# A change to a kernel

A Trainium2 kernel in Tile. Each change is traced through the code before it is run; then its result is given, and at the end why.

## The inputs

From the reference program:

~~~python
D_MODEL = 1024
BATCH = 1
SEQ = 2048
DEPTH = 1
GRID_W = 64
CTX_LEN = 256
FOURIER_WIDTH = D_MODEL // 4
FOURIER_GROUPS = 4
FOURIER_GROUP_DIM = FOURIER_WIDTH // FOURIER_GROUPS
RET_WIDTH = D_MODEL - FOURIER_WIDTH
RET_HEADS = 6
RET_V_DIM = RET_WIDTH // RET_HEADS
RET_QK_DIM = RET_V_DIM // 2
RET_QK_WIDTH = RET_HEADS * RET_QK_DIM
RET_CHUNK = 128
ROPE_BASE = 10000.0
D_FF = -(-8 * D_MODEL // (3 * 256)) * 256
PROJ_WIDTH = FOURIER_WIDTH + 2 * RET_QK_WIDTH + 2 * RET_WIDTH
LN_EPS = 1e-6
DEEPNORM_ALPHA = (2.0 * DEPTH) ** 0.25
DEEPNORM_BETA = (8.0 * DEPTH) ** -0.25
kernel_name = "hymba_fnet_retnet_deepnorm_dit"
F32 = jnp.float32
_first_inputs = setup_inputs
_narrow_inputs = setup_inputs
~~~

The reference program's inputs, by name, type and shape:

~~~text
x: float32 [1, 2048, 1024]
c: float32 [1, 1024]
ctx: float32 [1, 256, 1024]
c_ctx: float32 [1024]
w_mod: float32 [1, 1024, 6144]
b_mod: float32 [1, 6144]
w_in: float32 [1, 1024, 2560]
w_out: float32 [1, 1024, 1024]
decay_fwd: float32 [1, 6]
decay_bwd: float32 [1, 6]
ln1_g: float32 [1, 1024]
ln1_b: float32 [1, 1024]
w_ffn_gate: float32 [1, 1024, 2816]
w_ffn_up: float32 [1, 1024, 2816]
w_ffn_down: float32 [1, 2816, 1024]
ln2_g: float32 [1, 1024]
ln2_b: float32 [1, 1024]
~~~

## The kernel

This version passes the check below. Parts that the changes do not touch are left out, as marked.

~~~python
from contextlib import ExitStack
import numpy as np
import concourse.bass as bass
import concourse.tile as tile
from concourse import bass_utils, mybir
from concourse._compat import with_exitstack
F32 = mybir.dt.float32
F16 = mybir.dt.float16
AF = mybir.ActivationFunctionType
ALU = mybir.AluOpType
PSUM = bass.MemoryType.PSUM
P = 128
D = 1024
KT = D // P
SEQ = 2048
CTX = 256
NT = SEQ // P
NB = 4
BT = SEQ // NB
DFF = 2816
NJ = DFF // P
FW = 256
HEADS = 6
QKW = 384
RW = 768
PAIRS = 3
EPS = 1e-6
ALPHA = 2.0**0.25
SW = 256.0
SU = 16.0
SH = 16.0
SZ = 16.0
ISU = 1.0 / (SW * SU)
def _constants():
    tok = np.arange(SEQ)
# ... lines 36 to 68 left out
def layer_kernel(ctx: ExitStack, tc: tile.TileContext, a, out):
    nc = tc.nc
    V, S, G, T, Q = nc.vector, nc.scalar, nc.gpsimd, nc.tensor, nc.sync
# ... lines 72 to 76 left out
    w_out = a["w_out"][0]
    wg_in = a["w_ffn_gate"][0]
    wu_in = a["w_ffn_up"][0]
    wd_in = a["w_ffn_down"][0]
    outv = out[0]
# ... lines 82 to 85 left out
    def mk(pool, shape, dt=F32, tag=None, bufs=1):
        return pool.tile(shape, dt, name=nm(tag), tag=tag, bufs=bufs)
    dram = ctx.enter_context(tc.tile_pool(name="dram", bufs=1, space=bass.MemoryType.DRAM))
    def dram_tile(shape, dt, s):
        return dram.tile(shape, dt, name=nm(s), tag=nm(s), bufs=1)
    cp = ctx.enter_context(tc.tile_pool(name="const", bufs=1))
    def const(shape, tag, dt=F32):
        return cp.tile(shape, dt, name=tag, tag=tag, bufs=1)
    ident = const([P, P], "ident")
    Q.dma_start(ident, a["ident"])
    ones = const([P, 1], "ones")
    V.memset(ones, 1.0)
# ... lines 98 to 103 left out
    Q.dma_start(brow, b_mod.rearrange("o (k p) -> (o k) p", p=P))
    def split(hi, lo, raw, scale=SW):
        S.activation(hi, raw, AF.Copy, scale=scale)
        V.scalar_tensor_tensor(lo, raw, scale, hi, ALU.mult, ALU.subtract)
    def mm3(o, sh, sl, mh, ml, first, last):
        T.matmul(o, sh, mh, start=first, stop=False)
        T.matmul(o, sh, ml, start=False, stop=False)
        T.matmul(o, sl, mh, start=False, stop=last)
    def stats(pool, tiles, n, eps=EPS):
        mv = mk(pool, [P, n, 2], tag="mv", bufs=2)
        for i, xt in enumerate(tiles):
            st = mk(pool, [P, 2, 6], tag="st", bufs=2)
            for hf in range(2):
                V.bn_stats(st[:, hf], xt[:, hf * 512 : hf * 512 + 512])
            V.bn_aggr(mv[:, i], st.rearrange("p a b -> p (a b)"))
        ve = mk(pool, [P, n], tag="ve", bufs=2)
        V.tensor_scalar_add(ve, mv[:, :, 1], eps)
        rstd = mk(pool, [P, n], tag="rstd", bufs=2)
        G.tensor_tensor(rstd, ve, mhalf[:, 0:n], ALU.pow)
        nmr = mk(pool, [P, n], tag="nmr", bufs=2)
        V.scalar_tensor_tensor(nmr, mv[:, :, 0], -1.0, rstd, ALU.mult, ALU.mult)
        return rstd, nmr
    es_a = ExitStack()
    pa = es_a.enter_context(tc.tile_pool(name="pa", bufs=1, space=PSUM))
    ca = es_a.enter_context(tc.tile_pool(name="consta", bufs=1))
    up = es_a.enter_context(tc.tile_pool(name="u", bufs=1))
    wp = es_a.enter_context(tc.tile_pool(name="wa", bufs=1))
    es_f = ExitStack()
    ftp = es_f.enter_context(tc.tile_pool(name="ft", bufs=1))
    es_s = ExitStack()
    sp = es_s.enter_context(tc.tile_pool(name="start", bufs=1))
    pc = mk(pa, [P, 512], tag="misc", bufs=2)
# ... lines 136 to 141 left out
    for i in range(2):
        V.tensor_scalar(bmod[:, :, :, i], pb_[:, :, i], SU, SU * i, ALU.mult, ALU.add)
    def gemv(pool, raw, v, cols, tag):
        acc = mk(pool, [P, cols], tag=tag, bufs=2)
        V.tensor_scalar_mul(acc, raw[:, 0], sil[:, v, 0:1])
        for k in range(1, KT):
            V.scalar_tensor_tensor(acc, raw[:, k], sil[:, v, k : k + 1], acc, ALU.mult, ALU.add)
        return acc
# ... lines 150 to 153 left out
    uhi = [up.tile([P, KT, BT], F16, name=f"uhi{b}", tag=f"uhi{b}", bufs=1) for b in range(NB)]
    ulo = [up.tile([P, KT, BT], F16, name=f"ulo{b}", tag=f"ulo{b}", bufs=1) for b in range(NB)]
    chi = up.tile([P, KT, CTX], F16, name="chi", tag="chi", bufs=1)
    clo = up.tile([P, KT, CTX], F16, name="clo", tag="clo", bufs=1)
    def normalise(pool, xt):
        rstd, nmr = stats(pool, [xt], 1)
        S.activation(xt, xt, AF.Identity, scale=rstd, bias=nmr)
    def u_part(pool, xs, hi, lo, s, k, tag, on_act):
        w = len(xs) * P
        pt = mk(pa, [P, 512], tag=tag, bufs=1)
        for i, xt in enumerate(xs):
# ... lines 165 to 167 left out
        if on_act:
            S.activation(u32, pt[:, :w], AF.Identity, scale=s[:, 1:2], bias=s[:, 0:1])
        else:
            V.tensor_scalar(u32, pt[:, :w], s[:, 1:2], s[:, 0:1], ALU.mult, ALU.add)
        G.tensor_tensor(lo, u32, hi, ALU.subtract)
    def w_units(tiles, tag, segs, n):
        def unit(k2):
            raw = mk(wp, [P, 2, 512], tag="raw", bufs=2)
            at = 0
            for c0, w in segs:
                Q.dma_start(raw[:, :, at : at + w], w_in[k2 * 2 * P : (k2 + 1) * 2 * P, c0 : c0 + w].rearrange("(k p) n -> p k n", p=P))
                at += w
            for i in range(2):
                t = mk(wp, [P, 2, n], F16, tag=tag, bufs=KT)
                split(t[:, 0], t[:, 1], raw[:, i, :n])
                tiles.append(t)
        return [lambda k2=k2: unit(k2) for k2 in range(KT // 2)]
    def proj(ps, hi, lo, w, k, first=0, last=KT - 1, cols=slice(None)):
        mm3(ps, hi, lo, w[:, 0, cols], w[:, 1, cols], k == first, k == last)
    def load_x(b):
        r = []
        for i in range(4):
            t = mk(sp, [P, D], tag="x", bufs=9)
            Q.dma_start(t, x_in[(b * 4 + i) * P : (b * 4 + i + 1) * P])
            r.append(t)
        return r
    xs = {b: load_x(b) for b in range(2)}
    wf = []
    for unit in w_units(wf, "wgf", [(0, FW)], FW):
        unit()
    for b in range(2):
        for t in xs[b]:
            normalise(sp, t)
    fts = [mk(ftp, [P, 16, P], tag=f"fT{j}") for j in range(2)]
    F_TAGS = (("proj", 2), ("s0", 1), ("proj", 2), ("s1", 1))
# ... lines 203 to 211 left out
        raw = mk(sp, [P, KT, 2, P], tag="wm", bufs=3)
# ... lines 213 to 233 left out
    rope = ca.tile([P, NT, P], F32, name="rope", tag="rope", bufs=1)
# ... lines 235 to 278 left out
    dT = ca.tile([P, 6, P], F32, name="dT", tag="dT", bufs=1)
# ... lines 280 to 286 left out
    fp = es_f.enter_context(tc.tile_pool(name="four", bufs=1, reuse_waits="tile"))
# ... lines 288 to 291 left out
    c1, c2, c3 = (float(np.cos(np.pi * i / 8)) for i in (1, 2, 3))
    add, sub, mul = ALU.add, ALU.subtract, ALU.mult
    def fourier(j):
# ... lines 295 to 299 left out
        ee = mk(fp, [P, 4, P], tag="fee")
        eo = mk(fp, [P, 4, P], tag="feo")
        V.tensor_tensor(ee, e[:, 0:4], e[:, 4:8], add)
        V.tensor_tensor(eo, e[:, 0:4], e[:, 4:8], sub)
        R = mk(fp, [P, 9, P], tag="fR")
        J = mk(fp, [P, 9, P], tag="fJ")
# ... lines 306 to 314 left out
        V.scalar_tensor_tensor(R[:, 2], f3[:, 2], c2, eo[:, 0], mul, add)
        V.scalar_tensor_tensor(R[:, 6], f3[:, 2], -c2, eo[:, 0], mul, add)
        V.scalar_tensor_tensor(J[:, 2], f3[:, 3], c2, eo[:, 2], mul, add)
        V.scalar_tensor_tensor(J[:, 6], f3[:, 3], c2, eo[:, 2], mul, sub)
        d = mk(fp, [P, 3, P], tag="fd")
        s = mk(fp, [P, 3, P], tag="fs")
        V.tensor_tensor(d, o[:, 1:4], o[:, 7:4:-1], sub)
        V.tensor_tensor(s, o[:, 1:4], o[:, 7:4:-1], add)
        V.scalar_tensor_tensor(q[:, 0], d[:, 1], c2, o[:, 0], mul, add)
# ... lines 324 to 342 left out
        Y = mk(fp, [P, 16, 256], tag="fY")
# ... lines 344 to 368 left out
    for j in range(2):
# ... lines 370 to 374 left out
        fourier(j)
    es_f.close()
    es_r = ExitStack()
    rt = es_r.enter_context(tc.tile_pool(name="ret", bufs=1, reuse_waits="tile"))
    rp = es_r.enter_context(tc.tile_pool(name="ret1", bufs=1, reuse_waits="tile"))
    rz = es_r.enter_context(tc.tile_pool(name="ret2", bufs=1, reuse_waits="tile"))
    q0, k0 = FW, FW + QKW
    v0, g0 = FW + 2 * QKW, FW + 2 * QKW + RW
    gate_rows = [dram_tile([1, D], F32, f"gate{i}") for i in range(2)]
    def mod_sum(c0, v):
        raw = mk(wp, [P, KT, P], tag="raw", bufs=2)
        Q.dma_start(raw, w_mod[:, c0 : c0 + P].rearrange("(k p) n -> p k n", p=P))
        return gemv(rp, raw, v, P, "macc")
    def ctx_cols(k):
        accs = [mod_sum(i * D + k * P, 1) for i in range(2)]
        pm = mk(pa, [P, 2], tag="zt", bufs=1)
        for i in range(2):
            T.matmul(pm[:, i : i + 1], accs[i], ones, start=True, stop=True)
        mod_cols(smod[1][k], pm, 0, k)
# ... lines 394 to 401 left out
        c0 = (2 + 3 * gi) * D + c * P
# ... lines 403 to 415 left out
    def keys(p, kh, vt):
        kz = mk(rp, [P, 2, 2, 64], tag="kz", bufs=2)
        V.tensor_tensor(
            kz,
            kh.rearrange("p (h o d) -> p h o d", h=2, o=1).broadcast_to([P, 2, 2, 64]),
            ze[:, 2 * p : 2 * p + 2].rearrange("p h (f o) -> p h f o", o=1).broadcast_to([P, 2, 2, 64]),
            ALU.mult,
        )
        kv = mk(pa, [P, 512], tag="misc", bufs=2)
        for h in range(2):
            T.matmul(kv[:, h * P : (h + 1) * P], kz[:, h].rearrange("p f d -> p (f d)"), vt[:, h * P : (h + 1) * P], start=True, stop=True)
        return kv
    class Pair:
# ... lines 429 to 432 left out
            self.ctx_done, self.arrived, self.scanned = False, -1, 0
        def wq_units(self):
            p = self.p
            return w_units(self.wq, "wq", [(q0 + p * P, P), (k0 + p * P, P), (v0 + p * 256, 256)], 512)
        def wg_units(self):
            return w_units(self.wg, "wgf", [(g0 + self.p * 256, 256)], 256)
        def slot(self, j):
            if j not in self.slots:
                self.slots[j] = mk(rt, [P, 256], tag=f"kvs{j}", bufs=1)
            return self.slots[j]
        def context(self):
            p, kvc = self.p, []
            for t in range(2):
                ps = mk(pa, [P, 512], tag="proj", bufs=2)
                ts_ = slice(t * P, (t + 1) * P)
                for k in range(KT):
                    proj(ps[:, 128:512], chi[:, k, ts_], clo[:, k, ts_], self.wq[k], k, cols=slice(128, 512))
                kvt = mk(rp, [P, 384], tag="ckv", bufs=1)
                S.activation(kvt, ps[:, 128:512], AF.Copy, scale=ISU)
                kvc.append(keys(p, kvt[:, 0:P], kvt[:, P:384]))
                if t == 0:
                    c0 = mk(rp, [P, 256], tag="kvc", bufs=1)
                    S.copy(c0, kvc[0][:, 0:256])
            for h in range(2):
                hs = slice(h * P, (h + 1) * P)
                gc = gch[:, 2 * p + h : 2 * p + h + 1]
                V.scalar_tensor_tensor(self.slot(0)[0:64, hs], c0[0:64, hs], gc[0:64], kvc[1][0:64, hs], ALU.mult, ALU.add)
# ... lines 460 to 539 left out
        def gate(self, t, c):
            b, tt = divmod(t, 4)
            ts_ = slice(tt * P, (tt + 1) * P)
            ps = mk(pa, [P, 512], tag="proj", bufs=2)
            for k in range(KT):
                proj(ps[:, 0:256], uhi[b][:, k, ts_], ulo[b][:, k, ts_], self.wg[k], k)
            c["sg", t] = mk(rz, [P, 256], tag="sg", bufs=8)
            S.activation(c["sg", t], ps[:, 0:256], AF.Silu, scale=ISU)
        def cross(self, two, c):
            if "z" not in c:
                c["z"] = mk(rz, [P, 4, 2, P], tag="z4", bufs=1)
            pc_ = mk(pa, [P, 2, 2, P], tag="misc", bufs=2)
            y = mk(rz, [P, 2, 2, P], tag="y", bufs=2)
            for i, t in enumerate(two):
                for h in range(2):
                    T.matmul(pc_[:, i, h], self.qxT[t][:, h], self.slots[t][:, h * P : (h + 1) * P], start=True, stop=True)
                V.tensor_tensor(y[:, i].rearrange("p h e -> p (h e)"), pc_[:, i].rearrange("p h e -> p (h e)"), self.yin[t], ALU.add)
            sq = mk(rz, [P, 4, P], tag="sq", bufs=1)
            S.activation(sq, y.rearrange("p c h e -> p (c h) e"), AF.Square)
            ss = mk(rz, [P, 4], tag="ss", bufs=2)
            V.reduce_sum(ss, sq, axis=mybir.AxisListType.X)
            V.tensor_scalar(ss, ss, 1.0 / (P * SZ * SZ), EPS / (SZ * SZ), ALU.mult, ALU.add)
            rs = mk(rz, [P, 4], tag="rs", bufs=2)
            G.tensor_tensor(rs, ss, mhalf, ALU.pow)
            for i, t in enumerate(two):
                for h in range(2):
                    i4 = i * 2 + h
                    V.scalar_tensor_tensor(c["z"][:, t % 4, h], y[:, i, h], rs[:, i4 : i4 + 1], c["sg", t][:, h * P : (h + 1) * P], ALU.mult, ALU.mult)
        def emit_z(self, b, c):
            for h in range(2):
                pz = mk(pa, [P, 4, P], tag="zt", bufs=1)
                for i in range(4):
                    T.transpose(pz[:, i], c["z"][:, i, h], ident)
                zT = mk(rz, [P, 4, 2, P], F16, tag="zT", bufs=2)
                S.copy(zT[:, :, 0], pz)
                V.tensor_tensor(zT[:, :, 1], pz, zT[:, :, 0], ALU.subtract)
                Q.dma_start(zsp[b][:, 2 + 2 * self.p + h], zT)
        def first_pass(self, side):
            prev = None
            for s in range(NT + 1):
                t = self.order[s] if s < NT else None
                quanta = self.project(t) if s < NT else iter(())
                next(quanta, None)
                next(quanta, None)
                if prev:
                    self.turn(*prev)
                next(quanta, None)
                if prev:
                    self.score(*prev)
                next(quanta, None)
                if s < NT:
                    c = {}
                    self.rotate(t, c)
                if prev:
                    self.inner(*prev)
                    self.arrived += 1
                    self.scans(2)
                prev = (t, c) if s < NT else None
                side(s)
            self.scans(NT)
        def second_pass(self, order, side):
            d = 0 if order[0] == 0 else 1
            prev = None
            for n in range(NB + 1):
                blk = order[n * 4 : n * 4 + 4]
                c = {}
                for i in range(4):
                    if blk:
                        self.gate(blk[i], c)
                    if i < 2:
                        for t in blk[2 * i : 2 * i + 2]:
                            self.scan1(d, t)
                        if prev:
                            self.cross(prev[0][2 * i : 2 * i + 2], prev[1])
                    side(n * 4 + i)
                if prev:
                    self.emit_z(prev[0][0] // 4, prev[1])
                prev = (blk, c)
    asc = list(range(NT))
    dsc = asc[::-1]
    orders = [(asc, dsc), (dsc, asc), (dsc, asc)]
    pairs = [Pair(p, orders[p][0]) for p in range(PAIRS)]
    rest = [lambda i=i, c=c: gate_row(i, c) for i in range(2) for c in range(KT)] + [lambda k=k: mod2_cols(k) for k in range(KT)]
    for unit in pairs[0].wq_units():
        unit()
    for p, pair in enumerate(pairs):
        wgu = pair.wg_units()
# ... lines 627 to 641 left out
        def side2(s):
            if s >= 2 and s % 2 == 0 and nxt:
                nxt.pop(0)()
            elif rest:
                rest.pop(0)()
        pair.first_pass(side1)
        while wgu:
            wgu.pop(0)()
        pair.second_pass(orders[p][1], side2)
    while rest:
        rest.pop(0)()
    es_r.close()
    es_a.close()
    A11, A12, S2, S3, A22, S1, S4 = range(7)
    def left(q, s):
        G.tensor_tensor(s[0], q[2], q[3], ALU.add)
        G.tensor_tensor(s[2], q[0], q[2], ALU.subtract)
        G.tensor_tensor(s[1], s[0], q[0], ALU.subtract)
        G.tensor_tensor(s[3], q[1], s[1], ALU.subtract)
        return [q[0], q[1], s[1], s[2], q[3], s[0], s[3]]
    def right(pool, q):
        t = [mk(pool, [P, 512], tag="wt", bufs=4) for _ in range(4)]
        G.tensor_tensor(t[0], q[1], q[0], ALU.subtract)
        G.tensor_tensor(t[1], q[3], t[0], ALU.subtract)
        G.tensor_tensor(t[2], q[3], q[1], ALU.subtract)
        G.tensor_tensor(t[3], q[2], t[1], ALU.subtract)
        ops = []
        for src in (q[0], q[2], t[1], t[2], t[3], t[0], q[3]):
            w = mk(pool, [P, 2, 512], F16, tag="ws", bufs=10)
            split(w[:, 0], w[:, 1], src)
            ops.append(w)
        return ops
    u2_d = dram_tile([P, 7, 4, 4, 2, P], F16, "u2")
    x1_d = [dram_tile([P, D], F32, "x1") for _ in range(NT)]
    es_c = ExitStack()
    ua = es_c.enter_context(tc.tile_pool(name="u2a", bufs=1, reuse_waits="tile"))
    u2 = [None, None]
    u2[1] = [ua.tile([P, 4, 4, 2, P], F16, name=f"u2a{o}", tag=f"u2a{o}", bufs=1) for o in range(7)]
    es_b = ExitStack()
    pb = es_b.enter_context(tc.tile_pool(name="pb", bufs=1, space=PSUM, reuse_waits="tile"))
    bl = es_b.enter_context(tc.tile_pool(name="bl", bufs=1, reuse_waits="tile"))
    bw = es_b.enter_context(tc.tile_pool(name="bw", bufs=1, reuse_waits="tile"))
    bx = es_b.enter_context(tc.tile_pool(name="bx", bufs=1, reuse_waits="tile"))
    bz = es_b.enter_context(tc.tile_pool(name="bz", bufs=1, reuse_waits="tile"))
    bs = es_b.enter_context(tc.tile_pool(name="bs", bufs=1, reuse_waits="tile"))
    bp = es_b.enter_context(tc.tile_pool(name="b", bufs=1, reuse_waits="tile"))
    def rows(pool, src, tag):
        t = mk(pool, [P, D], tag=tag)
        Q.dma_start(t, src.partition_broadcast(P))
        return t
    gt1 = rows(bp, gate_rows[0][0:1, :], "gt")
    wo = []
    for k in range(KT):
        raw = mk(bp, [P, D], tag="raw", bufs=2)
        Q.dma_start(raw, w_out[k * P : (k + 1) * P])
        V.tensor_tensor(raw, raw, gt1, ALU.mult)
        t = mk(bw, [P, 2, D], F16, tag="wo", bufs=KT)
        split(t[:, 0], t[:, 1], raw)
        wo.append(t)
    g1 = rows(bp, a["ln1_g"], "row0")
    b1 = rows(bp, a["ln1_b"], "row1")
    RS = SW * SZ
    def out_proj(t, between=None):
        b, i = divmod(t, 4)
        zt = mk(bz, [P, KT, 2, P], F16, tag="zt", bufs=4)
        Q.dma_start(zt, zsp[b][:, :, i])
        xr = mk(bx, [P, D], tag="xr", bufs=2)
        Q.dma_start(xr, x_in[t * P : (t + 1) * P])
        r = mk(bl, [P, D], tag="r", bufs=3)
        for hf in range(2):
            fs = slice(hf * 512, hf * 512 + 512)
            po = mk(pb, [P, 512], tag="po", bufs=4)
            for k in range(KT):
                mm3(po, zt[:, k, 0], zt[:, k, 1], wo[k][:, 0, fs], wo[k][:, 1, fs], k == 0, k == KT - 1)
            V.scalar_tensor_tensor(r[:, fs], xr[:, fs], ALPHA * RS, po, ALU.mult, ALU.add)
        if between:
            between()
        with tc.high_priority():
            rstd, nmr = stats(bl, [r], 1, EPS * RS * RS)
            S.activation(r, r, AF.Identity, scale=rstd, bias=nmr)
            V.tensor_tensor(r, r, g1, ALU.mult)
            V.tensor_tensor(r, r, b1, ALU.add)
            S.dma_start(x1_d[t], r)
            rstd, nmr = stats(bl, [r], 1)
            h = mk(bl, [P, D], tag="xh", bufs=4)
            S.activation(h, r, AF.Identity, scale=rstd, bias=nmr)
        return h
    def u2_part(sb, i, xh):
        q = mk(bl, [P, 4, 4, P], tag="q", bufs=1)
        for k in range(4):
            pt = mk(pb, [P, 2, 2, P], tag="tr", bufs=4)
            for c in range(2):
                for half in range(2):
                    kk = c * 4 + k
                    T.transpose(pt[:, c, half], xh[half][:, kk * P : (kk + 1) * P], ident)
            for c in range(2):
                s = smod2[c * 4 + k]
                dst = q.rearrange("p (f c) k t -> p c k f t", c=2)[:, c, k]
                if c:
                    S.activation(dst, pt[:, c], AF.Identity, scale=s[:, 1:2], bias=s[:, 0:1])
                else:
                    V.tensor_scalar(dst, pt[:, c], s[:, 1:2], s[:, 0:1], ALU.mult, ALU.add)
        sums = mk(bl, [P, 4, 4, P], tag="sums", bufs=1)
        ops = left([q[:, o] for o in range(4)], [sums[:, o] for o in range(4)])
        us = None if sb else mk(bs, [P, 7, 4, 2, P], F16, tag="us", bufs=1)
        for o, src in enumerate(ops):
            dst = u2[1][o][:, i] if sb else us[:, o]
            S.copy(dst[:, :, 0], src)
            (V if o in (2, 5) else G).tensor_tensor(dst[:, :, 1], src, dst[:, :, 0], ALU.subtract)
        if not sb:
            S.dma_start(u2_d[:, :, i], us)
    late = None
    for sb in (0, 1):
        for i in range(4):
            xh = [out_proj(sb * 8 + i)]
            xh.append(out_proj(sb * 8 + 4 + i, late))
            late = lambda a=(sb, i, xh): u2_part(*a)
    late()
    es_b.close()
    pcp = es_c.enter_context(tc.tile_pool(name="pc", bufs=1, space=PSUM, reuse_waits="tile"))
    cq = es_c.enter_context(tc.tile_pool(name="post", bufs=1, reuse_waits="tile"))
    ub = es_c.enter_context(tc.tile_pool(name="u2b", bufs=1, reuse_waits="tile"))
    cw = es_c.enter_context(tc.tile_pool(name="cw", bufs=1, reuse_waits="tile"))
    u2[0] = [None] * 7
    for o in range(6, -1, -1):
        u2[0][o] = ub.tile([P, 4, 4, 2, P], F16, name=f"u2b{o}", tag=f"u2b{o}", bufs=1)
    def weights(src, j):
        quads = []
        for c in range(4):
            raw = mk(cw, [P, 512], tag="raw", bufs=6)
            r0, c0 = (c // 2) * 512, (j + HJ * (c % 2)) * P
            Q.dma_start(raw.rearrange("p (k n) -> p k n", k=4), src[r0 : r0 + 512, c0 : c0 + P].rearrange("(k p) n -> p k n", p=P))
            quads.append(raw)
        return [t.rearrange("p s (k n) -> p s k n", k=4) for t in right(cw, quads)]
    HJ = NJ // 2
    h_d = [[dram_tile([P, HJ, 2, 512], F16, "h") for _ in range(7)] for _ in range(2)]
    wd_d = [dram_tile([P, HJ, 2, 512], F16, "wd") for _ in range(7)]
    w0 = weights(wg_in, 0)
    for o in range(7):
        Q.dma_start(u2[0][o], u2_d[:, o])
    gt2 = rows(cw, gate_rows[1][0:1, :], "gt")
    HS = SH * ISU
    for j in range(HJ):
        sg = [mk(cq, [P, 4, 512], tag="sg", bufs=2) for _ in range(2)]
        for gu, src in enumerate((wg_in, wu_in)):
            w = w0 if j == 0 and gu == 0 else weights(src, j)
            st = [{}, {}]
            def post(o, sb, ps):
                d = st[sb]
                def done(quad, src):
                    dst = sg[sb][:, quad]
                    if gu == 0:
                        V.tensor_tensor(dst, src, ps, ALU.add)
                        S.activation(dst, dst, AF.Silu, scale=ISU)
                    else:
                        c = mk(cq, [P, 512], tag="c", bufs=2)
                        V.tensor_tensor(c, src, ps, ALU.add)
                        V.scalar_tensor_tensor(dst, c, HS, dst, ALU.mult, ALU.mult)
                if o == 0:
                    d["p"] = mk(cq, [P, 512], tag="p", bufs=2)
                    S.copy(d["p"], ps)
                elif o == 1:
                    done(0, d["p"])
# ... lines 805 to 815 left out
                else:
                    done(1, d["a"])
            def prod(o, sb):
                ps = mk(pcp, [P, 512], tag="gu", bufs=8)
                pv = ps.rearrange("p (i t) -> p i t", i=4)
                for k in range(4):
                    mm3(pv, w[o][:, 0, k], w[o][:, 1, k], u2[sb][o][:, :, k, 0], u2[sb][o][:, :, k, 1], k == 0, k == 3)
                post(o, sb, ps)
# ... lines 824 to 827 left out
            else:
                for o in range(7):
                    for sb in range(2):
                        prod(o, sb)
        for sb in range(2):
            s = mk(cq, [P, 4, 512], tag="hs", bufs=1)
            ops = left([sg[sb][:, o] for o in range(4)], [s[:, o] for o in range(4)])
            for o, src in enumerate(ops):
                ht = mk(cq, [P, 2, 512], F16, tag="ht", bufs=4)
                S.copy(ht[:, 0], src)
                V.tensor_tensor(ht[:, 1], src, ht[:, 0], ALU.subtract)
                Q.dma_start(h_d[sb][o][:, j], ht)
        quads = []
        for c in range(4):
            raw = mk(cw, [P, 512], tag="raw", bufs=6)
            r0, c0 = (j + HJ * (c // 2)) * P, (c % 2) * 512
            Q.dma_start(raw, wd_in[r0 : r0 + P, c0 : c0 + 512])
            G.tensor_tensor(raw, raw, gt2[:, c0 : c0 + 512], ALU.mult)
            quads.append(raw)
        for o, t in enumerate(right(cw, quads)):
            Q.dma_start(wd_d[o][:, j], t)
    es_c.close()
    es_d = ExitStack()
    pd_ = es_d.enter_context(tc.tile_pool(name="pd", bufs=1, space=PSUM, reuse_waits="tile"))
    dq = es_d.enter_context(tc.tile_pool(name="d", bufs=1, reuse_waits="tile"))
    g2 = rows(dq, a["ln2_g"], "row0")
    b2 = rows(dq, a["ln2_b"], "row1")
    RS = SW * SH
    cuts = ((0, 4), (4, 8), (8, 11))
    def finish(t, c0, c1):
        x1 = mk(dq, [P, D], tag="x1", bufs=2)
        Q.dma_start(x1, x1_d[t])
        for hf, c in enumerate((c0, c1)):
            fs = slice(hf * 512, hf * 512 + 512)
            V.scalar_tensor_tensor(x1[:, fs], x1[:, fs], ALPHA * RS, c, ALU.mult, ALU.add)
        rstd, nmr = stats(dq, [x1], 1, EPS * RS * RS)
        S.activation(x1, x1, AF.Identity, scale=rstd, bias=nmr)
        V.tensor_tensor(x1, x1, g2, ALU.mult)
        V.tensor_tensor(x1, x1, b2, ALU.add)
        Q.dma_start(outv[t * P : (t + 1) * P], x1)
    st = [{} for _ in range(8)]
    for o in range(7):
        wt, ht = {}, {}
        for lo, hi in cuts:
            t = mk(dq, [P, hi - lo, 2, 512], F16, tag="wd", bufs=5)
            Q.dma_start(t, wd_d[o][:, lo:hi])
            for j in range(lo, hi):
                wt[j] = t[:, j - lo]
        for it in range(8):
            sb, i = divmod(it, 4)
            if i == 0:
                for lo, hi in cuts:
                    t = mk(dq, [P, hi - lo, 2, 512], F16, tag="h", bufs=8)
                    Q.dma_start(t, h_d[sb][o][:, lo:hi])
                    for j in range(lo, hi):
                        ht[j] = t[:, j - lo]
            ts_ = slice(i * P, (i + 1) * P)
            ps = mk(pd_, [P, 512], tag="pd", bufs=8)
            for j in range(HJ):
                mm3(ps, ht[j][:, 0, ts_], ht[j][:, 1, ts_], wt[j][:, 0], wt[j][:, 1], j == 0, j == HJ - 1)
            d = st[it]
            lo_t = sb * 8 + i
            if o < 4:
                nme = "pcab"[o]
                d[nme] = mk(dq, [P, 512], tag=nme, bufs=8)
                if o == 0:
                    S.copy(d[nme], ps)
                else:
                    V.tensor_tensor(d[nme], d["a" if o == 3 else "p"], ps, ALU.add)
            elif o == 4:
                V.tensor_tensor(d["p"], d["b"], ps, ALU.add)
            elif o == 5:
                V.tensor_tensor(d["b"], d["b"], ps, ALU.add)
                V.tensor_tensor(d["a"], d["a"], ps, ALU.add)
                finish(lo_t + 4, d["p"], d["b"])
            else:
                V.tensor_tensor(d["a"], d["a"], ps, ALU.add)
                finish(lo_t, d["c"], d["a"])
    es_d.close()
_INS = [
    "x", "c", "ctx", "c_ctx", "w_mod", "b_mod", "w_in", "w_out", "decay_fwd", "decay_bwd",
    "ln1_g", "ln1_b", "w_ffn_gate", "w_ffn_up", "w_ffn_down", "ln2_g", "ln2_b",
]
_OUTS = [((1, SEQ, D), "float32")]
def kernel(**inputs):
# ... lines 913 to 917 left out
    for name, v in given.items():
        arrays[f"in_{name}_dram"] = v
        args[name] = nc.dram_tensor(f"in_{name}_dram", v.shape, mybir.dt.from_np(v.dtype), kind="ExternalInput").ap()
    shape, dtype = _OUTS[0]
    out = nc.dram_tensor("out_0_dram", shape, mybir.dt.from_np(np.dtype(dtype)), kind="ExternalOutput").ap()
# ... lines 923 to 927 left out
~~~

## The check

Each version is built for the chip and then run in the instruction-level simulator with its race detector on. The run must end, and the outputs must be finite and agree with the reference within bounds. A version can fail by a data race, a semaphore race, a deadlock, NaN or inf, wrong values, a read of memory that it has not written, or a refusal by the build. The simulator fills memory that was never written with NaN and refuses most reads of bytes that still belong to an earlier tile. Tile gives a tile its slot at its first write; tiles of one tag take their slots in the order in which the code first writes them, while other ready work may be reordered; a deadlock over slots is found when the kernel is built. The race detector takes semaphore waits and drains, with what follows from them, as order. Queue order serves between TensorE's matmuls and transposes, except in the row-tile case below; on another engine it does not order a compute instruction's write after an earlier compute instruction's read, whatever the distance. It also counts as data races, when nothing orders them, two engines on one PSUM bank and 32-partition quadrant, reads included; two matmuls from different row tiles of one tiling mode into one bank and quadrant; and two Pool instructions in which different Q7 cores both read or both write the same 16 partitions, the cores being counted from each operand's start partition. A wait on an engine's compute instruction covers its earlier compute instructions. Most reads of SBUF or PSUM bytes last written under another tensor's name are refused, padding included.

## Change 1, to the kernel above

~~~diff
--- before.py
+++ after.py
@@ -91,6 +91,11 @@
     cp = ctx.enter_context(tc.tile_pool(name="const", bufs=1))
     def const(shape, tag, dt=F32):
         return cp.tile(shape, dt, name=tag, tag=tag, bufs=1)
+    wp = ctx.enter_context(tc.tile_pool(name="w", bufs=1))
+    def raw_tile(shape=(P, 2, 512), dt=F32):
+        return mk(wp, list(shape), dt, tag="raw", bufs=3)
+    def ws_tile(shape=(P, 2, 512), dt=F16):
+        return mk(wp, list(shape), dt, tag="ws", bufs=12)
     ident = const([P, P], "ident")
     Q.dma_start(ident, a["ident"])
     ones = const([P, 1], "ones")
@@ -109,12 +114,10 @@
         T.matmul(o, sh, mh, start=first, stop=False)
         T.matmul(o, sh, ml, start=False, stop=False)
         T.matmul(o, sl, mh, start=False, stop=last)
-    def stats(pool, tiles, n, eps=EPS):
+    def rstd_of(pool, sts, eps):
+        n = len(sts)
         mv = mk(pool, [P, n, 2], tag="mv", bufs=2)
-        for i, xt in enumerate(tiles):
-            st = mk(pool, [P, 2, 6], tag="st", bufs=2)
-            for hf in range(2):
-                V.bn_stats(st[:, hf], xt[:, hf * 512 : hf * 512 + 512])
+        for i, st in enumerate(sts):
             V.bn_aggr(mv[:, i], st.rearrange("p a b -> p (a b)"))
         ve = mk(pool, [P, n], tag="ve", bufs=2)
         V.tensor_scalar_add(ve, mv[:, :, 1], eps)
@@ -123,11 +126,18 @@
         nmr = mk(pool, [P, n], tag="nmr", bufs=2)
         V.scalar_tensor_tensor(nmr, mv[:, :, 0], -1.0, rstd, ALU.mult, ALU.mult)
         return rstd, nmr
+    def stats(pool, tiles, n, eps=EPS):
+        sts = []
+        for xt in tiles:
+            st = mk(pool, [P, 2, 6], tag="st", bufs=2)
+            for hf in range(2):
+                V.bn_stats(st[:, hf], xt[:, hf * 512 : hf * 512 + 512])
+            sts.append(st)
+        return rstd_of(pool, sts, eps)
     es_a = ExitStack()
     pa = es_a.enter_context(tc.tile_pool(name="pa", bufs=1, space=PSUM))
     ca = es_a.enter_context(tc.tile_pool(name="consta", bufs=1))
     up = es_a.enter_context(tc.tile_pool(name="u", bufs=1))
-    wp = es_a.enter_context(tc.tile_pool(name="wa", bufs=1))
     es_f = ExitStack()
     ftp = es_f.enter_context(tc.tile_pool(name="ft", bufs=1))
     es_s = ExitStack()
@@ -170,17 +180,22 @@
         else:
             V.tensor_scalar(u32, pt[:, :w], s[:, 1:2], s[:, 0:1], ALU.mult, ALU.add)
         G.tensor_tensor(lo, u32, hi, ALU.subtract)
-    def w_units(tiles, tag, segs, n):
+    def w_units(tiles, segs, n):
         def unit(k2):
-            raw = mk(wp, [P, 2, 512], tag="raw", bufs=2)
+            raw = raw_tile()
             at = 0
             for c0, w in segs:
                 Q.dma_start(raw[:, :, at : at + w], w_in[k2 * 2 * P : (k2 + 1) * 2 * P, c0 : c0 + w].rearrange("(k p) n -> p k n", p=P))
                 at += w
-            for i in range(2):
-                t = mk(wp, [P, 2, n], F16, tag=tag, bufs=KT)
-                split(t[:, 0], t[:, 1], raw[:, i, :n])
-                tiles.append(t)
+            if n == 512:
+                for i in range(2):
+                    t = ws_tile()
+                    split(t[:, 0], t[:, 1], raw[:, i])
+                    tiles.append(t)
+            else:
+                t = ws_tile((P, 2, 2, n))
+                split(t[:, :, 0], t[:, :, 1], raw[:, :, :n])
+                tiles.extend((t[:, 0], t[:, 1]))
         return [lambda k2=k2: unit(k2) for k2 in range(KT // 2)]
     def proj(ps, hi, lo, w, k, first=0, last=KT - 1, cols=slice(None)):
         mm3(ps, hi, lo, w[:, 0, cols], w[:, 1, cols], k == first, k == last)
@@ -193,7 +208,7 @@
         return r
     xs = {b: load_x(b) for b in range(2)}
     wf = []
-    for unit in w_units(wf, "wgf", [(0, FW)], FW):
+    for unit in w_units(wf, [(0, FW)], FW):
         unit()
     for b in range(2):
         for t in xs[b]:
@@ -316,8 +331,7 @@
         V.scalar_tensor_tensor(R[:, 6], f3[:, 2], -c2, eo[:, 0], mul, add)
         V.scalar_tensor_tensor(J[:, 2], f3[:, 3], c2, eo[:, 2], mul, add)
         V.scalar_tensor_tensor(J[:, 6], f3[:, 3], c2, eo[:, 2], mul, sub)
-        d = mk(fp, [P, 3, P], tag="fd")
-        s = mk(fp, [P, 3, P], tag="fs")
+        d, s = ee[:, 0:3], eo[:, 0:3]
         V.tensor_tensor(d, o[:, 1:4], o[:, 7:4:-1], sub)
         V.tensor_tensor(s, o[:, 1:4], o[:, 7:4:-1], add)
         V.scalar_tensor_tensor(q[:, 0], d[:, 1], c2, o[:, 0], mul, add)
@@ -375,14 +389,14 @@
         fourier(j)
     es_f.close()
     es_r = ExitStack()
-    rt = es_r.enter_context(tc.tile_pool(name="ret", bufs=1, reuse_waits="tile"))
-    rp = es_r.enter_context(tc.tile_pool(name="ret1", bufs=1, reuse_waits="tile"))
-    rz = es_r.enter_context(tc.tile_pool(name="ret2", bufs=1, reuse_waits="tile"))
+    rt = es_r.enter_context(tc.tile_pool(name="ret", bufs=1, side="right", reuse_waits="tile"))
+    rp = es_r.enter_context(tc.tile_pool(name="ret1", bufs=1, side="right", reuse_waits="tile"))
+    rz = es_r.enter_context(tc.tile_pool(name="ret2", bufs=1, side="right", reuse_waits="tile"))
     q0, k0 = FW, FW + QKW
     v0, g0 = FW + 2 * QKW, FW + 2 * QKW + RW
     gate_rows = [dram_tile([1, D], F32, f"gate{i}") for i in range(2)]
     def mod_sum(c0, v):
-        raw = mk(wp, [P, KT, P], tag="raw", bufs=2)
+        raw = raw_tile((P, KT, P))
         Q.dma_start(raw, w_mod[:, c0 : c0 + P].rearrange("(k p) n -> p k n", p=P))
         return gemv(rp, raw, v, P, "macc")
     def ctx_cols(k):
@@ -433,9 +447,9 @@
             self.ctx_done, self.arrived, self.scanned = False, -1, 0
         def wq_units(self):
             p = self.p
-            return w_units(self.wq, "wq", [(q0 + p * P, P), (k0 + p * P, P), (v0 + p * 256, 256)], 512)
+            return w_units(self.wq, [(q0 + p * P, P), (k0 + p * P, P), (v0 + p * 256, 256)], 512)
         def wg_units(self):
-            return w_units(self.wg, "wgf", [(g0 + self.p * 256, 256)], 256)
+            return w_units(self.wg, [(g0 + self.p * 256, 256)], 256)
         def slot(self, j):
             if j not in self.slots:
                 self.slots[j] = mk(rt, [P, 256], tag=f"kvs{j}", bufs=1)
@@ -447,11 +461,11 @@
                 ts_ = slice(t * P, (t + 1) * P)
                 for k in range(KT):
                     proj(ps[:, 128:512], chi[:, k, ts_], clo[:, k, ts_], self.wq[k], k, cols=slice(128, 512))
-                kvt = mk(rp, [P, 384], tag="ckv", bufs=1)
+                kvt = mk(rz, [P, 384], tag="sq", bufs=1)
                 S.activation(kvt, ps[:, 128:512], AF.Copy, scale=ISU)
                 kvc.append(keys(p, kvt[:, 0:P], kvt[:, P:384]))
                 if t == 0:
-                    c0 = mk(rp, [P, 256], tag="kvc", bufs=1)
+                    c0 = mk(rz, [P, 256], tag="y", bufs=2)
                     S.copy(c0, kvc[0][:, 0:256])
             for h in range(2):
                 hs = slice(h * P, (h + 1) * P)
@@ -543,7 +557,7 @@
             ps = mk(pa, [P, 512], tag="proj", bufs=2)
             for k in range(KT):
                 proj(ps[:, 0:256], uhi[b][:, k, ts_], ulo[b][:, k, ts_], self.wg[k], k)
-            c["sg", t] = mk(rz, [P, 256], tag="sg", bufs=8)
+            c["sg", t] = mk(rz, [P, 256], tag="sg", bufs=7)
             S.activation(c["sg", t], ps[:, 0:256], AF.Silu, scale=ISU)
         def cross(self, two, c):
             if "z" not in c:
@@ -615,6 +629,20 @@
                 if prev:
                     self.emit_z(prev[0][0] // 4, prev[1])
                 prev = (blk, c)
+    wo = [[], []]
+    gt1 = []
+    def wo_unit(hf, k2, make):
+        if not gt1:
+            t = raw_tile((P, D))
+            Q.dma_start(t, gate_rows[0][0:1, :].partition_broadcast(P))
+            gt1.append(t)
+        raw = raw_tile()
+        Q.dma_start(raw, w_out[k2 * 2 * P : (k2 + 1) * 2 * P, hf * 512 : hf * 512 + 512].rearrange("(k p) n -> p k n", p=P))
+        for i in range(2):
+            V.tensor_tensor(raw[:, i], raw[:, i], gt1[0][:, hf * 512 : hf * 512 + 512], ALU.mult)
+            t = make()
+            split(t[:, 0], t[:, 1], raw[:, i])
+            wo[hf].append(t)
     asc = list(range(NT))
     dsc = asc[::-1]
     orders = [(asc, dsc), (dsc, asc), (dsc, asc)]
@@ -644,12 +672,10 @@
                 nxt.pop(0)()
             elif rest:
                 rest.pop(0)()
+            elif p == PAIRS - 1 and s >= 3 and s % 2 and s < 11:
+                wo_unit(0, s // 2 - 1, ws_tile)
         pair.first_pass(side1)
-        while wgu:
-            wgu.pop(0)()
         pair.second_pass(orders[p][1], side2)
-    while rest:
-        rest.pop(0)()
     es_r.close()
     es_a.close()
     A11, A12, S2, S3, A22, S1, S4 = range(7)
@@ -659,17 +685,22 @@
         G.tensor_tensor(s[1], s[0], q[0], ALU.subtract)
         G.tensor_tensor(s[3], q[1], s[1], ALU.subtract)
         return [q[0], q[1], s[1], s[2], q[3], s[0], s[3]]
-    def right(pool, q):
-        t = [mk(pool, [P, 512], tag="wt", bufs=4) for _ in range(4)]
-        G.tensor_tensor(t[0], q[1], q[0], ALU.subtract)
-        G.tensor_tensor(t[1], q[3], t[0], ALU.subtract)
-        G.tensor_tensor(t[2], q[3], q[1], ALU.subtract)
-        G.tensor_tensor(t[3], q[2], t[1], ALU.subtract)
+    def right(qa, qb):
+        q0, q1, q2, q3 = qa[:, 0], qa[:, 1], qb[:, 0], qb[:, 1]
         ops = []
-        for src in (q[0], q[2], t[1], t[2], t[3], t[0], q[3]):
-            w = mk(pool, [P, 2, 512], F16, tag="ws", bufs=10)
+        def op(src):
+            w = ws_tile()
             split(w[:, 0], w[:, 1], src)
             ops.append(w)
+        t1 = ws_tile((P, 512), F32)
+        op(q0)
+        op(q2)
+        G.tensor_tensor(q0, q1, q0, ALU.subtract)
+        G.tensor_tensor(t1, q3, q0, ALU.subtract)
+        G.tensor_tensor(q1, q3, q1, ALU.subtract)
+        G.tensor_tensor(q2, q2, t1, ALU.subtract)
+        for src in (t1, q1, q2, q0, q3):
+            op(src)
         return ops
     u2_d = dram_tile([P, 7, 4, 4, 2, P], F16, "u2")
     x1_d = [dram_tile([P, D], F32, "x1") for _ in range(NT)]
@@ -679,25 +710,17 @@
     u2[1] = [ua.tile([P, 4, 4, 2, P], F16, name=f"u2a{o}", tag=f"u2a{o}", bufs=1) for o in range(7)]
     es_b = ExitStack()
     pb = es_b.enter_context(tc.tile_pool(name="pb", bufs=1, space=PSUM, reuse_waits="tile"))
-    bl = es_b.enter_context(tc.tile_pool(name="bl", bufs=1, reuse_waits="tile"))
-    bw = es_b.enter_context(tc.tile_pool(name="bw", bufs=1, reuse_waits="tile"))
-    bx = es_b.enter_context(tc.tile_pool(name="bx", bufs=1, reuse_waits="tile"))
-    bz = es_b.enter_context(tc.tile_pool(name="bz", bufs=1, reuse_waits="tile"))
-    bs = es_b.enter_context(tc.tile_pool(name="bs", bufs=1, reuse_waits="tile"))
-    bp = es_b.enter_context(tc.tile_pool(name="b", bufs=1, reuse_waits="tile"))
+    def right_pool(es, name):
+        return es.enter_context(tc.tile_pool(name=name, bufs=1, side="right", reuse_waits="tile"))
+    bl, bp, bw, bx, bz = [right_pool(es_b, n) for n in ("bl", "b", "bw", "bx", "bz")]
+    es_u = ExitStack()
+    bs = es_u.enter_context(tc.tile_pool(name="bs", bufs=1, reuse_waits="tile"))
     def rows(pool, src, tag):
         t = mk(pool, [P, D], tag=tag)
         Q.dma_start(t, src.partition_broadcast(P))
         return t
-    gt1 = rows(bp, gate_rows[0][0:1, :], "gt")
-    wo = []
-    for k in range(KT):
-        raw = mk(bp, [P, D], tag="raw", bufs=2)
-        Q.dma_start(raw, w_out[k * P : (k + 1) * P])
-        V.tensor_tensor(raw, raw, gt1, ALU.mult)
-        t = mk(bw, [P, 2, D], F16, tag="wo", bufs=KT)
-        split(t[:, 0], t[:, 1], raw)
-        wo.append(t)
+    for k2 in range(KT // 2):
+        wo_unit(1, k2, lambda: mk(bw, [P, 2, 512], F16, tag="wo", bufs=KT))
     g1 = rows(bp, a["ln1_g"], "row0")
     b1 = rows(bp, a["ln1_b"], "row1")
     RS = SW * SZ
@@ -712,7 +735,7 @@
             fs = slice(hf * 512, hf * 512 + 512)
             po = mk(pb, [P, 512], tag="po", bufs=4)
             for k in range(KT):
-                mm3(po, zt[:, k, 0], zt[:, k, 1], wo[k][:, 0, fs], wo[k][:, 1, fs], k == 0, k == KT - 1)
+                mm3(po, zt[:, k, 0], zt[:, k, 1], wo[hf][k][:, 0], wo[hf][k][:, 1], k == 0, k == KT - 1)
             V.scalar_tensor_tensor(r[:, fs], xr[:, fs], ALPHA * RS, po, ALU.mult, ALU.add)
         if between:
             between()
@@ -750,39 +773,68 @@
             (V if o in (2, 5) else G).tensor_tensor(dst[:, :, 1], src, dst[:, :, 0], ALU.subtract)
         if not sb:
             S.dma_start(u2_d[:, :, i], us)
+    u2[0] = [None] * 7
+    def u2_early(o):
+        u2[0][o] = ue.tile([P, 4, 4, 2, P], F16, name=f"u2b{o}", tag=f"u2b{o}", bufs=1)
+        Q.dma_start(u2[0][o], u2_d[:, o])
     late = None
     for sb in (0, 1):
         for i in range(4):
+            if sb and i == 1:
+                es_u.close()
+                ue = es_c.enter_context(tc.tile_pool(name="u2e", bufs=1, reuse_waits="tile"))
+                u2_early(0)
+                u2_early(1)
             xh = [out_proj(sb * 8 + i)]
             xh.append(out_proj(sb * 8 + 4 + i, late))
             late = lambda a=(sb, i, xh): u2_part(*a)
     late()
     es_b.close()
     pcp = es_c.enter_context(tc.tile_pool(name="pc", bufs=1, space=PSUM, reuse_waits="tile"))
+    ue = es_c.enter_context(tc.tile_pool(name="u2b", bufs=1, reuse_waits="tile"))
     cq = es_c.enter_context(tc.tile_pool(name="post", bufs=1, reuse_waits="tile"))
-    ub = es_c.enter_context(tc.tile_pool(name="u2b", bufs=1, reuse_waits="tile"))
-    cw = es_c.enter_context(tc.tile_pool(name="cw", bufs=1, reuse_waits="tile"))
-    u2[0] = [None] * 7
-    for o in range(6, -1, -1):
-        u2[0][o] = ub.tile([P, 4, 4, 2, P], F16, name=f"u2b{o}", tag=f"u2b{o}", bufs=1)
     def weights(src, j):
-        quads = []
-        for c in range(4):
-            raw = mk(cw, [P, 512], tag="raw", bufs=6)
-            r0, c0 = (c // 2) * 512, (j + HJ * (c % 2)) * P
-            Q.dma_start(raw.rearrange("p (k n) -> p k n", k=4), src[r0 : r0 + 512, c0 : c0 + P].rearrange("(k p) n -> p k n", p=P))
-            quads.append(raw)
-        return [t.rearrange("p s (k n) -> p s k n", k=4) for t in right(cw, quads)]
+        raws = []
+        for c in range(2):
+            raw = raw_tile((P, 2, 4, P))
+            Q.dma_start(raw, src[c * 512 : c * 512 + 512].rearrange("(k p) (c n) -> p c k n", p=P, c=2)[:, :, :, j * P : (j + 1) * P])
+            raws.append(raw.rearrange("p c k n -> p c (k n)"))
+        return [t.rearrange("p s (k n) -> p s k n", k=4) for t in right(*raws)]
     HJ = NJ // 2
     h_d = [[dram_tile([P, HJ, 2, 512], F16, "h") for _ in range(7)] for _ in range(2)]
     wd_d = [dram_tile([P, HJ, 2, 512], F16, "wd") for _ in range(7)]
     w0 = weights(wg_in, 0)
-    for o in range(7):
-        Q.dma_start(u2[0][o], u2_d[:, o])
-    gt2 = rows(cw, gate_rows[1][0:1, :], "gt")
+    for o in range(2, 7):
+        u2_early(o)
+    gt2 = rows(cq, gate_rows[1][0:1, :], "gt")
     HS = SH * ISU
     for j in range(HJ):
         sg = [mk(cq, [P, 4, 512], tag="sg", bufs=2) for _ in range(2)]
+        sums = {}
+        def h_out(sb, o, src):
+            ht = mk(cq, [P, 2, 512], F16, tag="ht", bufs=4)
+            S.copy(ht[:, 0], src)
+            V.tensor_tensor(ht[:, 1], src, ht[:, 0], ALU.subtract)
+            Q.dma_start(h_d[sb][o][:, j], ht)
+        def h_part(sb, quad):
+            h = [sg[sb][:, o] for o in range(4)]
+            if quad == 0:
+                h_out(sb, A11, h[0])
+            elif quad == 3:
+                sums[sb] = mk(cq, [P, 3, 512], tag="hs", bufs=2)
+                s1, s2, s3 = (sums[sb][:, o] for o in range(3))
+                h_out(sb, A22, h[3])
+                G.tensor_tensor(s1, h[2], h[3], ALU.add)
+                G.tensor_tensor(s3, h[0], h[2], ALU.subtract)
+                G.tensor_tensor(s2, s1, h[0], ALU.subtract)
+                h_out(sb, S3, s3)
+                h_out(sb, S1, s1)
+                h_out(sb, S2, s2)
+            elif quad == 1:
+                s4 = sums[sb][:, 0]
+                G.tensor_tensor(s4, h[1], sums[sb][:, 1], ALU.subtract)
+                h_out(sb, A12, h[1])
+                h_out(sb, S4, s4)
         for gu, src in enumerate((wg_in, wu_in)):
             w = w0 if j == 0 and gu == 0 else weights(src, j)
             st = [{}, {}]
@@ -797,6 +849,7 @@
                         c = mk(cq, [P, 512], tag="c", bufs=2)
                         V.tensor_tensor(c, src, ps, ALU.add)
                         V.scalar_tensor_tensor(dst, c, HS, dst, ALU.mult, ALU.mult)
+                        h_part(sb, quad)
                 if o == 0:
                     d["p"] = mk(cq, [P, 512], tag="p", bufs=2)
                     S.copy(d["p"], ps)
@@ -829,80 +882,104 @@
                 for o in range(7):
                     for sb in range(2):
                         prod(o, sb)
-        for sb in range(2):
-            s = mk(cq, [P, 4, 512], tag="hs", bufs=1)
-            ops = left([sg[sb][:, o] for o in range(4)], [s[:, o] for o in range(4)])
-            for o, src in enumerate(ops):
-                ht = mk(cq, [P, 2, 512], F16, tag="ht", bufs=4)
-                S.copy(ht[:, 0], src)
-                V.tensor_tensor(ht[:, 1], src, ht[:, 0], ALU.subtract)
-                Q.dma_start(h_d[sb][o][:, j], ht)
-        quads = []
-        for c in range(4):
-            raw = mk(cw, [P, 512], tag="raw", bufs=6)
-            r0, c0 = (j + HJ * (c // 2)) * P, (c % 2) * 512
-            Q.dma_start(raw, wd_in[r0 : r0 + P, c0 : c0 + 512])
-            G.tensor_tensor(raw, raw, gt2[:, c0 : c0 + 512], ALU.mult)
-            quads.append(raw)
-        for o, t in enumerate(right(cw, quads)):
+        raws = []
+        for c in range(2):
+            raw = raw_tile()
+            Q.dma_start(raw.rearrange("p c n -> p (c n)"), wd_in[(j + HJ * c) * P : (j + HJ * c + 1) * P])
+            G.tensor_tensor(raw.rearrange("p c n -> p (c n)"), raw.rearrange("p c n -> p (c n)"), gt2, ALU.mult)
+            raws.append(raw)
+        for o, t in enumerate(right(*raws)):
             Q.dma_start(wd_d[o][:, j], t)
     es_c.close()
     es_d = ExitStack()
     pd_ = es_d.enter_context(tc.tile_pool(name="pd", bufs=1, space=PSUM, reuse_waits="tile"))
     dq = es_d.enter_context(tc.tile_pool(name="d", bufs=1, reuse_waits="tile"))
-    g2 = rows(dq, a["ln2_g"], "row0")
-    b2 = rows(dq, a["ln2_b"], "row1")
     RS = SW * SH
-    cuts = ((0, 4), (4, 8), (8, 11))
-    def finish(t, c0, c1):
-        x1 = mk(dq, [P, D], tag="x1", bufs=2)
-        Q.dma_start(x1, x1_d[t])
-        for hf, c in enumerate((c0, c1)):
-            fs = slice(hf * 512, hf * 512 + 512)
-            V.scalar_tensor_tensor(x1[:, fs], x1[:, fs], ALPHA * RS, c, ALU.mult, ALU.add)
-        rstd, nmr = stats(dq, [x1], 1, EPS * RS * RS)
-        S.activation(x1, x1, AF.Identity, scale=rstd, bias=nmr)
-        V.tensor_tensor(x1, x1, g2, ALU.mult)
-        V.tensor_tensor(x1, x1, b2, ALU.add)
-        Q.dma_start(outv[t * P : (t + 1) * P], x1)
-    st = [{} for _ in range(8)]
+    cuts = [(lo, min(lo + 2, HJ)) for lo in range(0, HJ, 2)]
+    def wd_load(o):
+        r = []
+        for j in range(HJ):
+            t = mk(dq, [P, 2, 512], F16, tag="wd", bufs=HJ) if o % 2 else ws_tile()
+            Q.dma_start(t, wd_d[o][:, j])
+            r.append(t)
+        return r
+    def h_load(o, sb):
+        r = []
+        for lo, hi in cuts:
+            if o == 0 and sb == 0 and hi <= 6:
+                t = raw_tile((P, 2, 2, 512), F16)
+            else:
+                t = mk(dq, [P, 2, 2, 512], F16, tag="h", bufs=12)
+            Q.dma_start(t[:, : hi - lo], h_d[sb][o][:, lo:hi])
+            r.extend(t[:, j - lo] for j in range(lo, hi))
+        return r
+    tok = [(it // 4) * 8 + it % 4 for it in range(8)]
+    res = {}
+    def res_load(t):
+        res[t] = mk(dq, [P, D], tag="res", bufs=16)
+        Q.dma_start(res[t], x1_d[t])
+    half = [slice(0, 512), slice(512, 1024)]
+    st6 = {}
+    def residual(t, hf, c):
+        V.scalar_tensor_tensor(res[t][:, half[hf]], res[t][:, half[hf]], ALPHA * RS, c, ALU.mult, ALU.add)
+    def moments(t, hf):
+        if t not in st6:
+            st6[t] = mk(dq, [P, 2, 6], tag="st6", bufs=16)
+        V.bn_stats(st6[t][:, hf], res[t][:, half[hf]])
+    def finish(t):
+        rstd, nmr = rstd_of(dq, [st6[t]], EPS * RS * RS)
+        for hf in half:
+            r = res[t][:, hf]
+            S.activation(r, r, AF.Identity, scale=rstd, bias=nmr)
+            V.tensor_tensor(r, r, g2[:, hf], ALU.mult)
+            V.tensor_tensor(r, r, b2[:, hf], ALU.add)
+            Q.dma_start(outv[t * P : (t + 1) * P, hf], r)
+    pt = [None] * 8
     for o in range(7):
-        wt, ht = {}, {}
-        for lo, hi in cuts:
-            t = mk(dq, [P, hi - lo, 2, 512], F16, tag="wd", bufs=5)
-            Q.dma_start(t, wd_d[o][:, lo:hi])
-            for j in range(lo, hi):
-                wt[j] = t[:, j - lo]
+        w = wd_load(o)
         for it in range(8):
             sb, i = divmod(it, 4)
             if i == 0:
-                for lo, hi in cuts:
-                    t = mk(dq, [P, hi - lo, 2, 512], F16, tag="h", bufs=8)
-                    Q.dma_start(t, h_d[sb][o][:, lo:hi])
-                    for j in range(lo, hi):
-                        ht[j] = t[:, j - lo]
+                h = h_load(o, sb)
+                if o == 0 and sb == 0:
+                    g2 = rows(dq, a["ln2_g"], "row0")
+                    b2 = rows(dq, a["ln2_b"], "row1")
+            t = tok[it]
+            if o < 2:
+                res_load(t + 4 * (o == 0))
             ts_ = slice(i * P, (i + 1) * P)
             ps = mk(pd_, [P, 512], tag="pd", bufs=8)
             for j in range(HJ):
-                mm3(ps, ht[j][:, 0, ts_], ht[j][:, 1, ts_], wt[j][:, 0], wt[j][:, 1], j == 0, j == HJ - 1)
-            d = st[it]
-            lo_t = sb * 8 + i
-            if o < 4:
-                nme = "pcab"[o]
-                d[nme] = mk(dq, [P, 512], tag=nme, bufs=8)
-                if o == 0:
-                    S.copy(d[nme], ps)
-                else:
-                    V.tensor_tensor(d[nme], d["a" if o == 3 else "p"], ps, ALU.add)
+                mm3(ps, h[j][:, 0, ts_], h[j][:, 1, ts_], w[j][:, 0], w[j][:, 1], j == 0, j == HJ - 1)
+            if o == 0:
+                pt[it] = mk(dq, [P, 512], tag="p", bufs=8)
+                S.copy(pt[it], ps)
+            elif o == 1:
+                c = mk(dq, [P, 512], tag="c", bufs=2)
+                V.tensor_tensor(c, pt[it], ps, ALU.add)
+                residual(t, 0, c)
+                moments(t, 0)
+            elif o == 2:
+                V.tensor_tensor(pt[it], pt[it], ps, ALU.add)
+            elif o == 3:
+                c = mk(dq, [P, 512], tag="c", bufs=2)
+                V.tensor_tensor(c, pt[it], ps, ALU.add)
+                residual(t, 1, pt[it])
+                residual(t + 4, 0, c)
+                residual(t + 4, 1, c)
             elif o == 4:
-                V.tensor_tensor(d["p"], d["b"], ps, ALU.add)
-            elif o == 5:
-                V.tensor_tensor(d["b"], d["b"], ps, ALU.add)
-                V.tensor_tensor(d["a"], d["a"], ps, ALU.add)
-                finish(lo_t + 4, d["p"], d["b"])
+                r = res[t + 4][:, half[0]]
+                V.tensor_tensor(r, r, ps, ALU.add)
+                moments(t + 4, 0)
             else:
-                V.tensor_tensor(d["a"], d["a"], ps, ALU.add)
-                finish(lo_t, d["c"], d["a"])
+                t4 = t + 4 if o == 5 else t
+                r = res[t4][:, half[1]]
+                V.tensor_tensor(r, r, ps, ALU.add)
+                moments(t4, 1)
+                if o == 5:
+                    r = res[t][:, half[1]]
+                    V.tensor_tensor(r, r, ps, ALU.add)
+                finish(t4)
     es_d.close()
 _INS = [
     "x", "c", "ctx", "c_ctx", "w_mod", "b_mod", "w_in", "w_out", "decay_fwd", "decay_bwd",
~~~

### Trace

1. The hunks in order:
 - A persistent pool `wp` ("w"): tag "raw" with 3 slots of 4096 B, tag "ws" with 12 slots of 2048 B. `stats` is split into `rstd_of` plus `bn_stats`; the old `wa` pool goes.
 - `w_units` takes ws tiles; at n=256 two k share one tile.
 - Fourier: `d, s = ee[:, 0:3], eo[:, 0:3]`.
 - The ret pools move to the right side; `mod_sum` takes `raw_tile`; `kvt` and `c0` change tags; "sg" goes from 8 to 7.
 - New `wo_unit`, `gt1` and `wo`; side2 calls it; the `while wgu` and `while rest` loops are removed.
 - `right` works in place on two raws.
 - Stage B: right-side pools, `bs` closed mid-loop, `u2_early`.
 - Stage C: new `weights` loads, `h_part`, w_down raws.
 - Stage D: `wd_load`, `h_load`, `res`, split moments.

2. ws occupancy. `wf` is 4 tiles (one per unit) and `wq` is 8, so 12 are full. wg0 needs 4, freed when `wf` is last read in the Fourier part. wq1 needs wq0's 8, freed when pair 0's first pass ends. Each request follows in code order the readers that free its slots. In pair 2's second pass, wg2 holds 4 and `wo[0]` takes wq2's 8, making 12 exactly. No request waits on a later one.

3. n=256 layout. `t = ws_tile((P, 2, 2, n))` is 2·2·256·2 = 2048 B. `split(t[:, :, 0], t[:, :, 1], raw[:, :, :n])` writes [k, hi/lo, n]; `t[:, 0]` is then [P, 2, n], as `proj` reads it. The pieces agree.

4. Does `wo[0]` get all four units? The branch needs `rest` empty at s=3, 5, 7, 9, giving k2=0..3. `rest` holds 16+8=24. A second pass calls side2 for s=0..19. With a four-unit `nxt` popped at s=2, 4, 6, 8, 16 calls pop `rest`, so pair 0 takes 16 and pair 1 the last 8. Pair 2 starts empty. The lines that set `nxt` and side1's use of `wgu` are left out, so this rests on `nxt` being the next pair's `wq_units`, as the printed calls suggest. With `rest` drained, all of `gate_rows[0]` is written before `gt1` is loaded, and DRAM tiles are tracked.

5. Is `gt1` a slot deadlock? It sits in a raw slot while 8 more raws pass, four in side2 and four before `g1`. Slots come from a free pool, so `gt1` keeps one and the raws alternate in the other two; each frees at its own last split. After `wo_unit(1, 3, ...)` `gt1` is free, before `weights` asks for two raws. No cycle forms. A strict ring would hang here, but slots are not a ring.

6. Smaller reuse in the ret phase. `kvt` takes the single "sq" slot (384 of 512 floats); its readers are `keys` only, done before the next `kvt`. `c0` takes one of two "y". For "sg", at block n the previous 4 are live, gate 0 makes 5, `cross` frees 2, gate 1 makes 4, `cross` frees 2. The peak of 5 is under 7.

7. Fourier alias. Printed readers of `eo` (`R[:, 2]`, `J[:, 6]`) precede the writes of `d` and `s`, and Tile tracks the overwrite. Whether `ee` or `eo` is read again after that lies in left-out lines.

8. `rstd_of`. The "st" tiles of all inputs now live together with 2 slots. Every printed call passes one tile, so one is held. Any other call is out of sight.

9. `right`. Old: t0=q1−q0, t1=q3−t0, t2=q3−q1, t3=q2−t1, order q0,q2,t1,t2,t3,t0,q3. New: q0 and q2 are split first, then q0←t0, t1, q1←t2, q2←t3; loop t1,q1,q2,q0,q3. Identical. It takes 8 ws, and t1 frees after its split. The next call finds 5 free of 12, and the rest come as `prod` consumes w[o]. In `weights`, c·1408+j·128 equals (j+11c)·128, so the columns match. The w_down raw c is rows j+11c with all 1024 columns, quads 2c and 2c+1.

10. Stage B's pools. `bs` is written only for sb=0; the last, `u2_part(0, 3)`, runs as `between` at sb=1, i=0. Closing at i=1 comes after it, and `late` is then (1, 0), which writes `u2[1]`. The left stack is ua, bs, then ua, u2e: last in, first out. `u2_early(0)` reads `u2_d` with all four i written. The waits are Tile's.

11. Space, stage B in bytes: w 36864, ua 57344, u2e 16384; right r 12288, xh 16384, q 8192, sums 8192, rows 8192, wo 16384, xr 8192, zt 16384. This makes 204800, plus about 400 for statistics and the consts, against about 212992. The consts are partly unseen, but `ident` and the printed others are small. Stage C: w 36864, the two u2 sets 114688, sg 16384, p 4096, c 4096, hs 12288, ht 8192, gt 4096 = 200704. The old version is 114688 + sg 16384, p 4096, c 4096, hs 8192, ht 8192 + cw's raw 12288, ws 20480, wt 8192, gt 4096 = 200704. That is equal, with the unseen post tags common to both. Stage D: w 36864, wd 22528, h 49152, res 65536, rows 8192, p 16384, c 4096, st6 1024 = 203776, plus small tiles.

12. `h_part`. Printed: `done(0)` at o=1 and `done(1)` at the last o. Quads 2 and 3 are in left-out lines; the recurrence gives C21 at o=4 and C22 at o=5. Quad 3 then reads h[2] and h[3], both finished. S1, S3, S2 match `left`; s4 overwrites slice 0 after S1's `h_out`, a tracked overwrite, and reads slice 1 = S2. The operands are SBUF on Pool, so legal there.

13. Stage D, by o: c=p+P1 goes to res[t] half 0; pt becomes a; b goes to both halves of res[t+4], a to half 1 of res[t]; o=4 adds to t+4 half 0; o=5 adds to half 1 of t+4 and of t; o=6 adds to t half 1. This equals the old p, b, c, a. o=0 loads t+4 and o=1 loads t, each before use. Both moments halves precede `finish`. For h at o=0, sb=0, three raws and three h tiles; the last cut reads only index 0, which is written. Each vector instruction has at most one PSUM input, which the Trainium skill's PSUM page allows.

14. Weighing: no printed line yields a fault. The riskiest access is `gt1` held in the three-slot raw tag, closed by slot allocation from a free pool and by its last reader preceding `weights`. Next come stage B space and the unseen Fourier and side1 lines. The forecast is that the version passes.

Verdict before the run: it passes the check (chance of passing: 80 in 100).

### Result

The version passed the check.

## Why change 1 passed

A near version deadlocked:

~~~text
DeadlockException: Deadlock detected!
Tile hs_2100_10279 (needed by I-10285, InstTensorTensor from kernel.py::828) is waiting for a slot of tag 'hs' of pool 'post' (bufs=1); all of that tag's slots are held by hs_2093_10242.
Tile sg_2123_10388 (needed by I-10463, InstTensorTensor from kernel.py::846) is waiting for a slot of tag 'sg' of pool 'post' (bufs=2); all of that tag's slots are held by sg_2037_9819, sg_2038_9820.
Tile raw_2252_11233 (needed by I-11234, InstDMACopy from kernel.py::800) is waiting for a slot of tag 'raw' of pool 'w' (bufs=3); all of that tag's slots are held by raw_2221_10989, raw_2222_10991, raw_2251_11231.
[cut]
~~~

From that version to this one:

~~~diff
--- before.py
+++ after.py
@@ -822,5 +822,5 @@
                 h_out(sb, A11, h[0])
             elif quad == 3:
-                sums[sb] = mk(cq, [P, 4, 512], tag="hs", bufs=1)
+                sums[sb] = mk(cq, [P, 3, 512], tag="hs", bufs=2)
                 s1, s2, s3 = (sums[sb][:, o] for o in range(3))
                 h_out(sb, A22, h[3])
@@ -832,5 +832,5 @@
                 h_out(sb, S2, s2)
             elif quad == 1:
-                s4 = sums[sb][:, 3]
+                s4 = sums[sb][:, 0]
                 G.tensor_tensor(s4, h[1], sums[sb][:, 1], ALU.subtract)
                 h_out(sb, A12, h[1])
~~~

The place most easily broken is the life of `sums[sb]`. It is created at quad 3 and last read at quad 1, which the printed `done(1, d["a"])` puts at the last `o`. The printed loop, the `else` of a branch whose head is left out, is `for o in range(7): for sb in range(2)`, so there both `sb` tiles are first written before either reaches quad 1. The line that keeps this right is `mk(cq, [P, 3, 512], tag="hs", bufs=2)`.

The near version had `bufs=1`. Its message matches: hs_2100, needed by an InstTensorTensor, waits while hs_2093 holds the only slot; these are likely `sums[1]` and `sums[0]`. The holder cannot be released until `h_out(0, S4, s4)` has run. That call's `ht` tile comes, in code order, after the `ht` tiles of `h_out(1, S3, s3)` and its successors, which need hs_2100. Tiles of one tag are first written in code order (the stated Tile rule), so reordering cannot break the cycle. The sg and raw waits likely follow from it.

The original kernel also had `bufs=1`, but its `for sb in range(2)` ran one tile's whole `left` and `ht` work before the next. Writing `s4` to slice 0, after `h_out(sb, S1, s1)`, lets three slices suffice: 2 × 6144 = 12288 B.

On a chip. No chip run of this version is shown, and a pass in the simulator leaves that open.

The trace in hindsight. The forecast was right. The verdict came from step 14, which found no fault in any step. The omission is in step 12: it checked values and the reuse of slice 0, yet never asked how many "hs" tiles live at once, and step 14 named `gt1` as the riskiest access. Steps 4 and 7 rested on left-out lines, step 8 left other `stats` calls open, and step 12 guessed when quads 2 and 3 finish. The pass settles for this check the doubts on `nxt`, the `ee`/`eo` reuse, the space totals and the slots of "raw" and "ws".

To carry over. When a tile's creation and last read move into different trips of an outer loop with an inner loop over copies, count how many copies live at once against the tag's `bufs`, and check whether the releasing reader needs another tag whose order lies behind the waiter.
